# A change to a kernel

A Trainium2 kernel in raw Bass. Each change is traced through the code before it is run; then its result is given, and at the end why.

## The inputs

From the reference program:

~~~python
D_MODEL = 1024
BATCH = 1
SEQ = 256
DEPTH = 2
DEC_BATCH = 8
DEC_SEQ = 1
PAST_LEN = 2048
PAGE_SIZE = 128
N_EVEN = (DEPTH + 1) // 2
N_ODD = DEPTH // 2
MIX_WIDTH = D_MODEL
GLA_HEADS = 4
GLA_VALUE = MIX_WIDTH // 2
GLA_DV = GLA_VALUE // GLA_HEADS
GLA_DK = GLA_DV // 2
GLA_LOWRANK = 16
GATE_NORMALIZER = 16.0
GLA_CHUNK = 64
CONV_CH = MIX_WIDTH - GLA_VALUE
CONV_K = 3
IN0_WIDTHS = (GLA_HEADS * GLA_DK, GLA_HEADS * GLA_DK, GLA_VALUE, GLA_VALUE, GLA_LOWRANK,
              CONV_CH, CONV_CH, CONV_CH)
IN0_DIM = sum(IN0_WIDTHS)
S5_WIDTH = D_MODEL
S5_GROUP = 16
S5_GROUPS = S5_WIDTH // S5_GROUP
S5_STATE = 64
D_FF = 11 * 256
N_EXPERTS = 8
TOP_K = 2
D_FF_EXPERT = 7 * D_MODEL // 2
EPS = 1e-6
kernel_name = "hybrid_gla_shortconv_s5_moe_decode_step"
~~~

The reference program's inputs, by name, type and shape:

~~~text
x_prompt: float32 [1, 256, 1024]
x_sample: float32 [8, 1, 1024]
c_prompt: float32 [1, 1024]
c_sample: float32 [8, 1024]
state_gla: float32 [8, 1, 4, 64, 128]
state_conv: float32 [8, 1, 2, 512]
state_s5_re: float32 [8, 1, 64, 64]
state_s5_im: float32 [8, 1, 64, 64]
w_ada: float32 [2, 1024, 6144]
b_ada: float32 [2, 6144]
g_norm: float32 [2, 4, 1024]
w_in0: float32 [1, 1024, 3088]
w_gate_up: float32 [1, 16, 256]
b_gate_up: float32 [1, 256]
g_head_norm: float32 [1, 128]
w_conv: float32 [1, 3, 512]
w_out0: float32 [1, 1024, 1024]
w_ffn_gate: float32 [1, 1024, 2816]
w_ffn_up: float32 [1, 1024, 2816]
w_ffn_down: float32 [1, 2816, 1024]
w_in1: float32 [1, 1024, 1024]
s5_a_re: float32 [1, 64, 64]
s5_a_im: float32 [1, 64, 64]
s5_log_dt: float32 [1, 64]
s5_b_re: float32 [1, 64, 64, 16]
s5_b_im: float32 [1, 64, 64, 16]
s5_c_re: float32 [1, 64, 16, 64]
s5_c_im: float32 [1, 64, 16, 64]
s5_d: float32 [1, 64, 16]
w_glu: float32 [1, 1024, 2048]
w_router: float32 [1, 1024, 8]
w_exp_gate: float32 [1, 8, 1024, 3584]
w_exp_up: float32 [1, 8, 1024, 3584]
w_exp_down: float32 [1, 8, 3584, 1024]
~~~

## The kernel

This version passes the check below. Parts that the changes do not touch are left out, as marked.

~~~python
from contextlib import ExitStack
import numpy as np
import concourse.bass as bass
from concourse import mybir
ALU = mybir.AluOpType
ACT = mybir.ActivationFunctionType
AX = mybir.AxisListType
F32 = mybir.dt.float32
F32R = mybir.dt.float32r
I32 = mybir.dt.int32
P = 128
D = 1024
KT = D // P
TP = 256
NS = 8
T = TP + NS
NC = 1 + NS
# ... lines 18 to 23 left out
EXPERTS = 8
# ... lines 25 to 28 left out
EPS = 1e-6
# ... lines 30 to 43 left out
TILES, _n = {}, 0
for _name, _count in (("ada0", 12), ("glr", 1), ("in0", N_IN0), ("ada1a", 4), ("gla", H), ("out0", KT),
                      ("ffn", 2 * FT), ("down", KT), ("in1", KT), ("ada1b", 8), ("glu", 2 * KT)):
    TILES[_name] = _n
    _n += _count
GROUPS = [range(i, min(i + 4, FT)) for i in range(0, FT, 4)]
# ... lines 50 to 52 left out
def hybrid_trunk(nc, x_prompt, x_sample, c_prompt, c_sample, state_gla, state_conv, state_s5_re, state_s5_im,
# ... lines 54 to 58 left out
    with ExitStack() as ctx:
        ctx.enter_context(nc.allow_non_contiguous_dma(reason="small vectors and states"))
        def sb(name, shape, dt=F32):
            return ctx.enter_context(nc.sbuf_tensor(name, shape, dt))
        def sem(name):
            return ctx.enter_context(nc.semaphore(name))
        ring = [sb(f"ring{i}", [P, PIECE]) for i in range(RING)]
        w_hi = [sb(f"w_hi{i}", [P, HALF], F32R) for i in range(3)]
        w_lo = [sb(f"w_lo{i}", [P, HALF], F32R) for i in range(3)]
        parts = sb("parts", [P, 2 * KT * T], F32R)
        xT = sb("xT", [P, KT, T])
        hT = sb("hT", [P, KT, T])
        fT = sb("fT", [P, KT, T])
        sq = sb("sq", [P, KT, T])
        rstd = sb("rstd", [P, T])
        modT = [sb(f"modT{i}", [P, 48, NC]) for i in range(2)]
        coefA = [sb(f"coefA{i}", [P, KT, NC]) for i in range(4)]
        coefG = [sb(f"coefG{i}", [P, KT, NC]) for i in range(4)]
        csT = sb("csT", [P, KT, NC])
        vecA = sb("vecA", [P, 96])
        vecB = sb("vecB", [P, 87])
        convT = sb("convT", [P, 4, 2 * NS])
        router_w = sb("router_w", [P, KT, EXPERTS])
        ident = sb("ident", [P, P])
        ones = sb("ones", [P, P])
        mean_d = sb("mean_d", [P, P])
        modrow = sb("modrow", [NC, W])
        half_rows = sb("half_rows", [P, 2])
# ... lines 87 to 92 stand in the diff
        tabi = sb("tabi", [P, 8], I32)
        ARENA = 12608
        arena = sb("arena", [P, ARENA])
        bank = [ctx.enter_context(nc.psum_tensor(f"bank{i}", [P, W], F32)) for i in range(8)]
        row_bank, ms_bank = bank[5], bank[6]
        def tile_bank(n):
            return bank[0 if TILES["ada1b"] <= n < TILES["glu"] else n % 4]
# ... lines 100 to 108 left out
        sq_flat = sq[:, :, :].rearrange("p a b -> p (a b)")
        fT_flat = fT[:, :, :].rearrange("p a b -> p (a b)")
        def bview(ap, shape, *dims):
            for d in dims:
                ap = ap.unsqueeze(d)
            return ap.broadcast_to(shape)
        xrow = view(0, 3, D)
        crow = view(3072, D, rows=NC)
# ... lines 117 to 178 left out
        before = view(9352, P)
# ... lines 180 to 204 left out
        ring_loaded = [sem(f"ring_loaded{i}") for i in range(RING)]
        half_loaded = [sem(f"half_loaded{i}") for i in range(HALVES)]
        c_loaded, vec_loaded, x_loaded, small_loaded, s0_loaded = (
            sem(n) for n in ("c_loaded", "vec_loaded", "x_loaded", "small_loaded", "s0_loaded"))
        consts_ready, v_step, p_step, a_step, t_step = (
# ... lines 210 to 217 stand in the diff
            sem(n) for n in ("tok_full", "tok_copied", "att_full", "att_masked", "ds_full", "s_ready"))
        spread_ready, kv_full, kv_added, mixed_o, mixed_y, conv_u = (
            sem(n) for n in ("spread_ready", "kv_full", "kv_added", "mixed_o", "mixed_y", "conv_u"))
        osq_ready, oms_ready, oinv_ready, orstd_ready = (
            sem(n) for n in ("osq_ready", "oms_ready", "oinv_ready", "orstd_ready"))
        s5_loaded, c_raw_loaded, s5_rows_ready, exp_ready, trig_ready, s5_cols_t, s5_cols = (
            sem(n) for n in ("s5_loaded", "c_raw_loaded", "s5_rows_ready", "exp_ready", "trig_ready", "s5_cols_t",
                             "s5_cols"))
        bb_ready, pads_ready, tr_full, tr_copied = (sem(n) for n in ("bb_ready", "pads_ready", "tr_full", "tr_copied"))
        whole_turns, turn_ready, table_ready, bu_full, bu_used, w_ready, z_ready, xre_ready, xim_ready, y_full, y_used = (
            sem(n) for n in ("whole_turns", "turn_ready", "table_ready", "bu_full", "bu_used", "w_ready", "z_ready",
                             "xre_ready", "xim_ready", "y_full", "y_used"))
        last_copied, gelu_ready, s5_t, s5_out, glu_ready, s5_stored = (
            sem(n) for n in ("last_copied", "gelu_ready", "s5_t", "s5_out", "glu_ready", "s5_stored"))
        logits_full, logits_copied, lg_full, xt_full, xt_copied, moe_consts, lg_ready, sel_ready, pos_full, jobs_ready = (
            sem(n) for n in ("logits_full", "logits_copied", "lg_full", "xt_full", "xt_copied", "moe_consts",
                             "lg_ready", "sel_ready", "pos_full", "jobs_ready"))
        first_half_used, hi_ready, lo_ready = (sem(n) for n in ("first_half_used", "hi_ready", "lo_ready"))
        gath_full, xg_hi_ready, xg_lo_ready, gate_full, up_full, g_ready, h_act_ready, ht_full, ht_hi_ready, ht_lo_ready, down_done = (
            sem(n) for n in ("gath_full", "xg_hi_ready", "xg_lo_ready", "gate_full", "up_full", "g_ready", "h_act_ready",
                             "ht_full", "ht_hi_ready", "ht_lo_ready", "down_done"))
        y_ready, pick_ready, pickw_ready, spread_full, spread_copied, back_full, back_added = (
            sem(n) for n in ("y_ready", "pick_ready", "pickw_ready", "spread_full", "spread_copied",
                             "back_full", "back_added"))
        outs_t, outs_copied, y_stored = sem("outs_t"), sem("outs_copied"), sem("y_stored")
        hid_ready, out_done = sem("hid_ready"), sem("out_done")
# ... lines 244 to 307 left out
                    body(k + EXPERTS)
            return more + EXPERTS
# ... lines 310 to 315 stand in the diff
                sp.dma_start(slot(i), src).then_inc(ring_loaded[i % RING], 16)
            def load(j, h, e, first=False):
                if not first:
                    sp.wait_ge(lo_ready, half_count(j, h - HALVES))
                elif h < 2 * RING:
                    sp.wait_ge(acc_full, used[NPIECES - RING + h // 2])
                else:
                    sp.wait_ge(xt_full, 6)
                kind, c = kinds[h // 2]
                if kind == "down":
                    at = W * c + W // 2 * (h % 2)
                    rows = w_exp_down[0].rearrange("e f n -> (e f) n")[bass.ds(e * FFE + at, W // 2), :]
                    src = rows.rearrange("(k p) n -> p k n", p=P)
                else:
# ... lines 330 to 332 left out
                    src = rows.rearrange("(k p) n -> p k n", p=P)
                to = half_ring[h % HALVES].rearrange("p (k n) -> p k n", n=D if kind == "down" else W)
                sp.dma_start(to, src).then_inc(half_loaded[h % HALVES], 16)
            def job(j, e, after):
# ... lines 337 to 346 left out
            sp.wait_ge(jobs_ready, 2)
# ... lines 348 to 350 left out
            after = expert_of(0)
# ... lines 352 to 356 left out
            njobs = more + EXPERTS
            end = sp.snap(loaded_count(njobs, 0))
            for b in range(3):
                for h in range(3 * b, min(3 * b + 3, HALVES)):
                    sp.wait_ge(half_loaded[h], end)
                sp.wait_ge(outs_copied, 2 * b + 2)
                if b < 2:
                    sp.dma_start(y_prompt[0, P * b:P * b + P, :], x_tok[:, b, :]).then_inc(y_stored, 16)
                else:
                    sp.dma_start(y_sample[:, 0, :], x_tok[0:NS, b, :]).then_inc(y_stored, 16)
            sp.wait_ge(y_stored, 48)
        @block.gpsimd
        def _(pool):
            count = [0]
            def step(ins):
                count[0] += 1
                ins.then_inc(p_step, 1)
                pool.wait_ge(p_step, count[0])
            step(pool.memset(ident[:, :], 0.0))
            pool.affine_select(out=ident[:, :], in_=ident[:, :], compare_op=ALU.not_equal, fill=1.0, base=0,
                               pattern=[[-1, P]], channel_multiplier=1).then_inc(consts_ready, 1)
# ... lines 378 to 383 stand in the diff
            step(pool.affine_select(out=attn_mask, in_=attn_mask, compare_op=ALU.is_ge, fill=0.0, base=0,
                                    pattern=[[1, P]], channel_multiplier=-1))
# ... lines 386 to 404 left out
            pool.wait_ge(acc_free, TILES["in0"] + N_IN0)
# ... lines 406 to 436 left out
            for i, src in enumerate((s5_a_re, s5_a_im)):
                pool.dma_start(s5_rows[:, i, :], src[0].rearrange("(t g) p -> t (g p)", g=2)).then_inc(s5_loaded, 16)
            pool.dma_start(log_dt[:, 0:2], s5_log_dt[0].rearrange("(t g) -> t g", g=2)).then_inc(s5_loaded, 16)
            for i, src in enumerate((s5_b_re, s5_b_im)):
                pool.dma_start(b_raw[:, i, :].rearrange("q (t i) -> q t i", i=16),
                               src[0].rearrange("(t g) p i -> (g p) t i", g=2)).then_inc(s5_loaded, 16)
            for i, src in enumerate((state_s5_re, state_s5_im)):
                pool.dma_start(s_rows[:, i, :].rearrange("q (h n) -> q h n", h=2),
                               src.rearrange("(h s) n (t g) p -> (s n t) h (g p)", h=2, g=2)).then_inc(s5_loaded, 16)
# ... lines 446 to 448 left out
            for i, src in enumerate((s5_c_re, s5_c_im)):
                pool.dma_start(c_raw[:, i, :].rearrange("q (k p) -> q k p", p=64),
                               src[0].rearrange("(k g) i p -> (g i) k p", g=8)).then_inc(c_raw_loaded, 16)
            pool.wait_ge(c_raw_loaded, 32)
            pool.wait_ge(bb_ready, 1)
            pool.wait_ge(acc_full, TILES["down"] + KT)
# ... lines 455 to 490 left out
            pool.wait_ge(glu_ready, KT)
# ... lines 492 to 505 left out
            pool.affine_select(out=valid[:, 2:3], in_=valid[:, 2:3], compare_op=ALU.is_gt, fill=0.0, base=NS,
# ... lines 507 to 512 left out
        def _(act):
            count = [0]
            tile = [0]
            norms = [0]
            def step(ins):
# ... lines 518 to 525 stand in the diff
                            (66, w_conv.rearrange("l j (t p) -> (l j t) p", p=P)),
                            (78, g_head_norm),
                            (79, s5_d.rearrange("l (t g) i -> (l t) (g i)", g=8))):
                act.dma_start(rawB[at:at + src.shape[0], :], src).then_inc(vec_loaded, 16)
            act.dma_start(conv_rows, state_conv.rearrange("s n j c -> (s n j) c")).then_inc(vec_loaded, 16)
            act.dma_start(xrow[:, 0:2, :], x_prompt[0].rearrange("(b p) d -> p b d", p=P)).then_inc(x_loaded, 16)
            act.dma_start(xrow[0:NS, 2, :], x_sample[:, 0, :]).then_inc(x_loaded, 16)
            def evac(out, func=ACT.Copy, rows=P, n=T, **more):
                act.wait_ge(acc_full, tile[0] + 1)
                act.activation(out, tile_bank(tile[0])[0:rows, 0:n], func, **more).then_inc(acc_free, 1)
                tile[0] += 1
            def ada(i):
# ... lines 538 to 548 stand in the diff
                act.wait_ge(xre_ready, j + 1)
                act.wait_ge(xim_ready, j + 1)
                act.activation(s_last[:, :, j], xri[j % 3][:, :, TP - 1], ACT.Copy)
                act.activation(s_out[:, :, :, j], xri[j % 3][:, :, TP:T], ACT.Copy).then_inc(last_copied, 1)
            act.wait_ge(start_t, 1)
            act.activation(csT[:, :, :].rearrange("p k c -> p (k c)"), bank[4][:, 0:KT * NC], ACT.Silu)\
# ... lines 555 to 562 stand in the diff
                    evac(pT[:, t, :], scale=0.125)
                elif OG <= t < CH_H:
                    evac(pT[:, t, :], ACT.Silu)
                else:
                    evac(pT[:, t, :])
            for a in range(2):
                act.wait_ge(z_full, a + 1)
                act.activation(e_pos[:, a, :], bank[6 + a][:, 0:T], ACT.Identity, bias=vecB[:, 64 + a:65 + a])\
# ... lines 571 to 573 left out
            step(act.activation(e_neg, e_neg, ACT.Exp, scale=-1.0))
            act.activation(e_neg, e_neg, ACT.Ln, bias=1.0).then_inc(gate_parts, 1)
            act.wait_ge(b_ready, 1)
            act.activation(e_pos, b_cum, ACT.Exp, scale=1.0 / 16)
            act.activation(e_neg, b_cum, ACT.Exp, scale=-1.0 / 16)
            act.wait_ge(b_ready, 2)
            act.activation(e_dec, e_dec, ACT.Exp, scale=1.0 / 16).then_inc(exps_ready, 1)
            for i in range(4):
                ada(12 + i)
            for h in range(H):
                evac(oT[:, h, :])
            act.wait_ge(acc_free, TILES["gla"] + H)
            act.activation(sq_flat[:, 0:H * T], oT.rearrange("p h t -> p (h t)"), ACT.Square).then_inc(osq_ready, 1)
            act.wait_ge(oinv_ready, 1)
            act.activation(head_rstd, head_rstd, ACT.Sqrt).then_inc(orstd_ready, 1)
# ... lines 589 to 599 stand in the diff
                        act.wait_ge(hid_ready, t - 3)
                    evac(silu_g[:, t % 4, :], ACT.Silu)
                for t in group:
                    evac(up_c[:, t % 4, :])
                if 8 in group:
# ... lines 605 to 609 left out
                    act.activation(R("sin"), R("turns"), ACT.Sin, scale=TWO_PI)
                    step(act.activation(R("cos"), R("turns"), ACT.Abs))
# ... lines 612 to 622 stand in the diff
                act.wait_ge(tr_full, 3 * k + n + 1)
                if n == 0:
# ... lines 625 to 628 left out
            def whole(j):
                if j >= 2:
                    act.wait_ge(table_ready, j - 1)
                step(act.activation(turn[j % 2], steps_t, ACT.Identity, scale=cols[:, 5, j:j + 1], bias=magic[:, :]))
                act.activation(turn[j % 2], turn[j % 2], ACT.Identity, bias=minus_magic[:, :])\
                    .then_inc(whole_turns, 1)
            def table(j):
# ... lines 636 to 638 left out
                    act.wait_ge(xim_ready, j - 2)
                tb = tables[j % 3]
# ... lines 641 to 647 stand in the diff
            for n in range(3):
                copy(0, n)
# ... lines 650 to 653 left out
            for j in range(S5T):
# ... lines 655 to 662 left out
                if j % 4 == 3:
                    ada(16 + j // 4)
# ... lines 665 to 667 left out
            act.activation(hT[:, :, :], hT[:, :, :], ACT.Gelu_apprx_tanh).then_inc(gelu_ready, 1)
# ... lines 669 to 676 left out
            for group in (range(0, 4), range(4, 8)):
                for t in group:
                    evac(fT[:, t, :])
                for t in group:
# ... lines 681 to 690 stand in the diff
                rows = P if n < 4 else NS
                act.wait_ge(xt_full, n + 1)
# ... lines 693 to 706 left out
            def job(j):
                act.activation(act_table[:, :], half_pi[:, :], ACT.Silu)
# ... lines 709 to 711 left out
                for m, (kind, c) in enumerate(kinds):
# ... lines 713 to 724 left out
                            ht_hi(c - 1)
                    if (kind, c) == ("down", NCHK - 2):
# ... lines 727 to 734 stand in the diff
            norms = [0]
            def step(ins):
                count[0] += 1
                ins.then_inc(v_step, 1)
                dve.wait_ge(v_step, count[0])
            def mod_rows(i):
                l, j = divmod(i, 12)
                dve.wait_ge(row_t, i + 1)
                rows = row_bank[:, 36 * (i % 2):36 * (i % 2) + 36].rearrange("p (t c) -> p t c", c=NC)
                b = vecA[:, 48 * l + 4 * j:48 * l + 4 * j + 4]
                dve.tensor_tensor(modT[l][:, 4 * j:4 * j + 4, :], rows, bview(b, [P, 4, NC], 2), ALU.add)\
                    .then_inc(mod_ready, 1)
            def coefs(l, part, which):
                g = [bview(vecB[:, (4 * l + 2 * part + j) * KT:(4 * l + 2 * part + j + 1) * KT], [P, KT, NC], 2)
                     for j in range(2)]
                at = 24 * part
                if which == "pre":
                    step(dve.scalar_tensor_tensor(out=coefA[2 * l + part][:, :, :], in0=modT[l][:, at + 8:at + 16, :],
                                                  scalar=1.0, in1=g[0], op0=ALU.add, op1=ALU.mult))
                else:
                    step(dve.tensor_tensor(coefG[2 * l + part][:, :, :], modT[l][:, at + 16:at + 24, :], g[1],
# ... lines 756 to 782 stand in the diff
            dve.tensor_copy(convT[:, :, :].rearrange("p k r -> p (k r)"), bank[7][:, 288:352]).then_inc(start_copied, 1)
            for k in range(KT):
# ... lines 785 to 792 stand in the diff
            for part in range(2):
                coefs(0, part, "pre")
                coefs(0, part, "post")
# ... lines 796 to 816 left out
            dve.tensor_copy(vs_tok, bank[4][0:NS, :]).then_inc(tok_copied, 1)
            mod_rows(12)
            dve.wait_ge(tok_full, 4)
            dve.tensor_copy(ks_tok, bank[6][0:NS, 0:256]).then_inc(tok_copied, 1)
# ... lines 821 to 823 left out
            for b in range(2):
                dve.wait_ge(att_full, b + 1)
                dve.tensor_tensor(attn[:, b, :].rearrange("p (h i) -> p h i", i=P),
                                  bank[6 + b][:, :].rearrange("p (h i) -> p h i", i=P),
                                  bview(attn_mask, [P, H, P], 1), ALU.mult).then_inc(att_masked, 1)
            for c in range(NCH):
                src = bank[(4, 6, 7, 4)[c]]
# ... lines 831 to 849 left out
            for h in range(H):
# ... lines 851 to 853 left out
                dve.tensor_tensor(spread_v[:, h % 2, :, :], bview(vs_tok[:, P * h:P * h + P], [NS, NS, P], 1),
                                  bview(ident[0:NS, 0:NS], [NS, NS, P], 2), ALU.mult).then_inc(spread_ready, 1)
                for u in range(2):
# ... lines 857 to 859 left out
                    part = s0[rows, 4 * u:4 * u + 4, h // 2, :]
                    dve.tensor_tensor(part, part, bank[(6, 7, 4)[n % 3]][rows, :].rearrange("p (s v) -> p s v", v=P),
                                      ALU.add).then_inc(kv_added, 1)
            dve.wait_ge(oms_ready, 1)
            for h in range(H):
                src = bank[5][:, 128:128 + T] if h == 3 else bank[(6, 7, 4)[h]][:, 0:T]
                ins = dve.tensor_scalar(head_rstd[:, h, :], src, 1.0 / P, EPS, ALU.mult, ALU.add)
            step(ins)
            dve.reciprocal(head_rstd, head_rstd).then_inc(oinv_ready, 1)
            dve.wait_ge(orstd_ready, 1)
            step(dve.tensor_tensor(oT, oT, head_rstd, ALU.mult))
# ... lines 871 to 877 stand in the diff
            def prepare(part):
                V = dve
                if part == 0:
                    V.wait_ge(exp_ready, 1)
                    dt = bview(log_dt[:, 2:4], [S5T, 2, 64], 2)
# ... lines 883 to 893 left out
                    step(V.reciprocal(R("den"), R("den")))
# ... lines 895 to 908 left out
            for t in range(FT):
                group = GROUPS[t // 4]
                dve.wait_ge(acc_free, TILES["ffn"] + group[0] + len(group) + t + 1)
# ... lines 912 to 919 left out
            f = [bview(cols[:, 3 + i, :], [P, S5T, 16], 2) for i in range(2)]
# ... lines 921 to 930 left out
            ab = [bview(cols[:, 1 + i, :], [P, NS, S5T], 1) for i in range(2)]
# ... lines 932 to 936 left out
            dve.tensor_tensor(s_in[:, 0, :, :], s_in[:, 0, :, :], s_out[:, 0, :, :], ALU.subtract)
            dve.tensor_tensor(s_in[:, 1, :, :], s_in[:, 1, :, :], s_out[:, 1, :, :], ALU.add).then_inc(s5_cols, 1)
# ... lines 939 to 945 stand in the diff
                dve.wait_ge(whole_turns, j + 1)
                t = turn[j % 2]
# ... lines 948 to 978 left out
            def s5_y(k):
                dve.wait_ge(y_full, 4 * k + 4)
                dve.scalar_tensor_tensor(out=hT[:, k, :], in0=uT[:, k, :], scalar=vecB[:, 79 + k:80 + k],
                                         in1=bank[6][:, 0:T], op0=ALU.mult, op1=ALU.add).then_inc(y_used, 1)
            rest(0)
            rest(1)
# ... lines 985 to 998 stand in the diff
            mod_rows(22)
            mod_rows(23)
# ... lines 1001 to 1003 left out
            coefs(1, 1, "post")
            for t in range(KT):
# ... lines 1006 to 1012 stand in the diff
            dve.wait_ge(lg_full, 1)
            dve.tensor_copy(lg[:, 0:2, :], bank[7][:, 0:16].rearrange("q (b e) -> q b e", e=EXPERTS))
            step(dve.tensor_copy(lg[0:NS, 2, :], bank[7][0:NS, 16:24]))
            by_e = lambda x: x.rearrange("q (b e) f -> q b e f", e=EXPERTS)
            mine, other = bview(lg, [P, 3, EXPERTS, EXPERTS], 3), bview(lg, [P, 3, EXPERTS, EXPERTS], 2)
# ... lines 1018 to 1020 left out
            dve.tensor_tensor(ex, lg, bview(m_tok, [P, 3, EXPERTS], 2), ALU.subtract).then_inc(lg_ready, 1)
            step(dve.tensor_tensor(by_e(cmp_b), by_e(cmp_b), bview(earlier, [P, 3, EXPERTS, EXPERTS], 1), ALU.mult))
# ... lines 1023 to 1027 left out
            step(dve.tensor_tensor(sel, sel, bview(valid, [P, 3, EXPERTS], 2), ALU.mult))
            dve.tensor_reduce(d_tok, comb, AX.X, ALU.add).then_inc(sel_ready, 1)
            dve.wait_ge(sel_ready, 1)
            step(dve.reciprocal(d_tok, d_tok))
            step(dve.tensor_tensor(d_tok, d_tok, valid, ALU.mult))
            step(dve.tensor_tensor(comb, comb, bview(d_tok, [P, 3, EXPERTS], 2), ALU.mult))
# ... lines 1034 to 1077 left out
            def back(j, pair):
                for k in range(2 * pair, 2 * pair + 2):
                    dve.wait_ge(back_full, KT * j + k + 1)
                    dve.tensor_tensor(fT[:, k, :], fT[:, k, :], bank[7 - k % 2][:, 0:T], ALU.add).then_inc(back_added, 1)
# ... lines 1082 to 1113 left out
            njobs = for_jobs(dve, job)
# ... lines 1115 to 1123 left out
        def _(pe):
            tile = [0]
            piece = [0]
            norms = [0]
            def mm(out, lhsT, rhs, start, stop):
                return pe.matmul(out, lhsT, rhs, start=start, stop=stop, skip_group_check=True)
            count = [0]
            def step(ins):
                count[0] += 1
                ins.then_inc(t_step, 1)
                pe.wait_ge(t_step, count[0])
            def next_tile():
                n = tile[0]
                if TILES["ada1b"] <= n <= TILES["glu"]:
                    pe.wait_ge(acc_free, n)
                elif n >= 4:
                    pe.wait_ge(acc_free, n - 3)
                tile[0] += 1
                return tile_bank(n)
# ... lines 1143 to 1147 left out
            def product(out, w, c, src, kts, first, last):
                for j, k in enumerate(kts):
                    ins = mm(out, w[:, j, c:c + P], src[:, k, :], first and j == 0, last and j == len(kts) - 1)
                return ins
            def ada_part(w, out, ks):
                for k in ks:
                    ins = mm(out[0:NC, :], csT[:, k, :], w[:, k, :], k == 0, k == KT - 1)
                if k == KT - 1:
                    ins.then_inc(acc_full, 1)
            def ada(i):
                ada_part(next_piece(), next_tile(), range(KT))
            def ada_rows(i):
                l_tile = (TILES["ada0"] + i) if i < 12 else (TILES["ada1a"] + i - 12 if i < 16 else TILES["ada1b"] + i - 16)
                pe.wait_ge(acc_free, l_tile + 1)
                if i:
                    pe.wait_ge(mod_ready, i)
                for q in range(4):
# ... lines 1165 to 1187 stand in the diff
            for k in range(4):
# ... lines 1189 to 1216 stand in the diff
            for a in range(2):
                mm(bank[6 + a][:, 0:T], gate_up_w[:, P * a:P * a + P], pT[0:LOWRANK, GLR, :], True, True)\
# ... lines 1219 to 1224 left out
            for h in range(H):
                ins = pe.transpose(bank[4][0:NS, P * h:P * h + P], pT[:, V + h, TP:T], ident[:, :])
            ins.then_inc(tok_full, 1)
            for i in range(2):
                ada(12 + i)
            ada_rows(12)
            pe.wait_ge(tok_copied, 1)
            for a in range(2):
                ins = pe.transpose(bank[6][0:NS, P * a:P * a + P], pT[:, K_ + a, TP:T], ident[:, :])
# ... lines 1234 to 1265 left out
            for n in range(2 * H):
# ... lines 1267 to 1272 left out
                mm(bank[(6, 7, 4)[n % 3]][:, :], ks_tok[:, P * (h // 2):P * (h // 2) + P],
                   spread_v[:, h % 2, 4 * u:4 * u + 4, :].rearrange("p s v -> p (s v)"), True, True).then_inc(kv_full, 1)
            pe.wait_ge(kv_added, 2 * H)
            for h in range(H):
                out = next_tile()
                rows, a = slice(64 * (h % 2), 64 * (h % 2) + 64), h // 2
                for b in range(2):
                    mm(out[:, P * b:P * b + P], v_tok[:, b, P * h:P * h + P], attn[:, b, P * h:P * h + P], b == 0, False)
                for c in range(1, NCH):
                    mm(out[:, CH * c:CH * c + CH], s_chunk[rows, c - 1, a, :], pT[rows, Q + a, CH * c:CH * c + CH],
                       False, False)
                for s in range(NS):
                    ins = mm(out[:, TP + s:TP + s + 1], s0[rows, s, a, :], pT[rows, Q + a, TP + s:TP + s + 1],
                             False, s == NS - 1)
                ins.then_inc(acc_full, 1)
            pe.wait_ge(osq_ready, 1)
            for h in range(H):
                out = bank[5][:, 128:128 + T] if h == 3 else bank[(6, 7, 4)[h]][:, 0:T]
                ins = mm(out, ones[:, :], sq_flat[:, T * h:T * h + T], True, True)
# ... lines 1292 to 1306 stand in the diff
                        ins = pe.transpose(bank[7][:, S5T * i:S5T * i + S5T], s5_rows[:, ROWS.index(name), :],
                                           ident[0:S5T, 0:S5T])
# ... lines 1309 to 1314 left out
            for i in range(4):
                outs = [next_tile()[:, 0:T] for _ in range(2)]
                for half in range(2):
# ... lines 1318 to 1320 left out
                        pe.wait_ge(hid_ready, kts[-1] + 1)
                    for j, out in enumerate(outs):
# ... lines 1323 to 1332 stand in the diff
                    pe.wait_ge(tr_copied, 3 * k + n)
                src = bb_pad.rearrange("q a b -> q (a b)") if n == 0 else c_pad[:, n - 1, :]
                for i in range(2 if n == 0 else 4):
                    ins = pe.transpose(bank[7][:, P * i:P * i + P], src[:, P * i:P * i + P], ident[:, :])
                ins.then_inc(tr_full, 1)
            def bu(j):
# ... lines 1339 to 1344 left out
                for i in range(2):
                    ins = mm(bank[1 + 2 * (j % 2) + i][:, 0:T], bbt[rows, k % 2, i, :], uT[rows, k, :], True, True)
# ... lines 1347 to 1359 left out
            pe.wait_ge(acc_free, TILES["in1"] + KT)
# ... lines 1361 to 1363 left out
            for j in range(S5T + 2):
# ... lines 1365 to 1370 left out
                if j < S5T:
                    if j % 4 == 0:
                        ada_w, ada_out = next_piece(), next_tile()
                    ada_part(ada_w, ada_out, range(2 * (j % 4), 2 * (j % 4) + 2))
                    if j % 4 == 2 and j > 4:
                        ada_rows(15 + j // 4)
            ada_rows(23)
# ... lines 1378 to 1388 left out
            pe.wait_ge(gelu_ready, 1)
            pe.wait_ge(s5_out, 2)
# ... lines 1391 to 1398 stand in the diff
                b, cols_ = n // 2, slice(P * (n // 2), min(P * (n // 2) + P, T))
                rows = cols_.stop - cols_.start
                for q in range(4):
                    ins = pe.transpose(bank[n % 4][0:rows, P * q:P * q + P], src[:, 4 * (n % 2) + q, cols_], ident[:, :])
                ins.then_inc(full, 1)
            for n in range(4):
                token_rows(hT, n, xt_full)
            pe.wait_ge(logits_copied, 1)
            for b in range(3):
                rows = P if b < 2 else NS
# ... lines 1409 to 1411 left out
            for n in range(4, 6):
                pe.wait_ge(xt_copied, n - 3)
                token_rows(hT, n, xt_full)
            pe.wait_ge(sel_ready, 1)
            for b in range(3):
                out = bank[7][:, EXPERTS * b:EXPERTS * b + EXPERTS]
                for a in range(b + 1):
                    mm(out, (before if a == b else ones[:, :]), sel[:, a, :], a == 0, a == b)
# ... lines 1420 to 1431 left out
            def back(j, pair):
                for k in range(2 * pair, 2 * pair + 2):
                    if k >= 2:
                        pe.wait_ge(back_added, KT * j + k - 1)
                    mm(bank[7 - k % 2][:, 0:T], y_job[:, k // 4, P * (k % 4):P * (k % 4) + P], spread, True, True)\
                        .then_inc(back_full, 1)
            def job(j):
# ... lines 1439 to 1460 left out
                def down(c):
# ... lines 1462 to 1477 left out
                for c in range(1, NCHK):
# ... lines 1479 to 1481 left out
                    if c == 1:
                        pe.wait_ge(back_added, KT * j + KT)
                    turn_h(c - 1)
                    hidden("up", c, up_full)
                    down(c - 1)
                    if c == 3:
                        pe.wait_ge(pickw_ready, j + 1)
                        for b in range(3):
                            rows = P if b < 2 else NS
# ... lines 1491 to 1496 left out
                down(NCHK - 1)
# ... lines 1498 to 1500 left out
            njobs = for_jobs(pe, job)
            pe.wait_ge(xg_lo_ready, 2 * njobs + 2)
            pe.wait_ge(y_ready, njobs)
            for pair in range(KT // 2):
# ... lines 1505 to 1512 stand in the diff
_INS = ["x_prompt", "x_sample", "c_prompt", "c_sample", "state_gla", "state_conv", "state_s5_re", "state_s5_im",
        "w_ada", "b_ada", "g_norm", "w_in0", "w_gate_up", "b_gate_up", "g_head_norm", "w_conv", "w_out0",
        "w_ffn_gate", "w_ffn_up", "w_ffn_down", "w_in1", "s5_a_re", "s5_a_im", "s5_log_dt", "s5_b_re", "s5_b_im",
        "s5_c_re", "s5_c_im", "s5_d", "w_glu", "w_router", "w_exp_gate", "w_exp_up", "w_exp_down"]
_OUTS = [((1, TP, D), "float32"), ((NS, 1, D), "float32"), ((1, 1, 4, 64, 128), "float32"),
         ((1, 1, 2, 512), "float32"), ((1, 1, 64, 64), "float32"), ((1, 1, 64, 64), "float32"),
         ((NS, 1, 4, 64, 128), "float32"), ((NS, 1, 2, 512), "float32"), ((NS, 1, 64, 64), "float32"),
         ((NS, 1, 64, 64), "float32")]
# ... lines 1521 to 1537 left out
~~~

## The check

Each version is built for the chip and then run in the instruction-level simulator with its race detector on. The run must end, and the outputs must be finite and agree with the reference within bounds. A version can fail by a data race, a semaphore race, a deadlock, NaN or inf, wrong values, a read of memory that it has not written, or a refusal by the build. The simulator fills memory that was never written with NaN and refuses most reads of bytes that still belong to an earlier tile.

## Change 1, to the kernel above

~~~diff
--- before.py
+++ after.py
@@ -87,6 +87,7 @@
         group_rows = sb("group_rows", [P, 8])
         minus_group_rows = sb("minus_group_rows", [P, 8])
         half_pi = sb("half_pi", [P, 1])
+        eps = sb("eps", [P, 1])
         act_table = sb("act_table", [P, 1])
         magic = sb("magic", [P, 1])
         minus_magic = sb("minus_magic", [P, 1])
@@ -210,8 +211,8 @@
             sem(n) for n in ("consts_ready", "v_step", "p_step", "a_step", "t_step"))
         start_t, start_copied, cs_ready = (sem(n) for n in ("start_t", "start_copied", "cs_ready"))
         acc_full, acc_free, row_t, mod_ready = (sem(n) for n in ("acc_full", "acc_free", "row_t", "mod_ready"))
-        sq_ready, ms_ready, inv_ready, rstd_ready, h_ready, x_ready = (
-            sem(n) for n in ("sq_ready", "ms_ready", "inv_ready", "rstd_ready", "h_ready", "x_ready"))
+        sq_ready, ms_ready, root_ready, scaled_ready, h_ready, x_ready = (
+            sem(n) for n in ("sq_ready", "ms_ready", "root_ready", "scaled_ready", "h_ready", "x_ready"))
         z_full, z_copied, gate_parts, b_ready, exps_ready, kd_ready, qk_ready = (
             sem(n) for n in ("z_full", "z_copied", "gate_parts", "b_ready", "exps_ready", "kd_ready", "qk_ready"))
         tok_full, tok_copied, att_full, att_masked, ds_full, s_ready = (
@@ -310,6 +311,8 @@
         block = ctx.enter_context(nc.Block())
         @block.sync
         def _(sp):
+            sp.dma_start(crow[0:1, :], c_prompt).then_inc(c_loaded, 16)
+            sp.dma_start(crow[1:NC, :], c_sample).then_inc(c_loaded, 16)
             for i, (src, k, n) in enumerate(pieces):
                 if i >= RING:
                     sp.wait_ge(acc_full, used[i - RING])
@@ -378,6 +381,7 @@
             pool.memset(ones[:, :], 1.0)
             pool.memset(mean_d[:, :], 1.0 / D)
             pool.memset(half_pi[:, :], HALF_PI)
+            pool.memset(eps[:, :], EPS)
             pool.memset(magic[:, :], MAGIC)
             pool.memset(minus_magic[:, :], -MAGIC).then_inc(consts_ready, 1)
             step(pool.memset(attn_mask, 1.0))
@@ -518,8 +522,6 @@
                 count[0] += 1
                 ins.then_inc(a_step, 1)
                 act.wait_ge(a_step, count[0])
-            act.dma_start(crow[0:1, :], c_prompt).then_inc(c_loaded, 16)
-            act.dma_start(crow[1:NC, :], c_sample).then_inc(c_loaded, 16)
             act.dma_start(rawA, b_ada.rearrange("l (t p) -> (l t) p", p=P)).then_inc(vec_loaded, 16)
             for at, src in ((0, g_norm.rearrange("l j (t p) -> (l j t) p", p=P)),
                             (64, b_gate_up.rearrange("l (t p) -> (l t) p", p=P)),
@@ -538,11 +540,27 @@
                 if i:
                     act.wait_ge(row_t, i)
                 evac(modrow[:, :], rows=NC, n=W)
-            def norm(src):
-                act.activation(sq[:, :, :], src[:, :, :], ACT.Square).then_inc(sq_ready, 1)
+            def square(k, src):
+                act.activation(sq[:, k, :], src, ACT.Square).then_inc(sq_ready, 1)
+            def evac_f(k):
+                act.wait_ge(acc_full, tile[0] + 1)
+                square(k, tile_bank(tile[0])[:, 0:T])
+                evac(fT[:, k, :])
+            def root():
+                act.activation(act_table[:, :], half_pi[:, :], ACT.Sqrt)
+                act.wait_ge(ms_ready, norms[0] + 1)
+                act.activation(rstd[:, :], ms_bank[:, 0:T], ACT.Sqrt, bias=eps[:, :]).then_inc(root_ready, 1)
                 norms[0] += 1
-                act.wait_ge(inv_ready, norms[0])
-                act.activation(rstd[:, :], rstd[:, :], ACT.Sqrt).then_inc(rstd_ready, 1)
+            def squares_of_x(n):
+                for k in range(KT):
+                    act.wait_ge(x_ready, KT * n + k + 1)
+                    square(k, xT[:, k, :])
+            def affine(l, part, n):
+                A, B = coefA[2 * l + part], modT[l][:, 24 * part:24 * part + 8, :]
+                for k in range(KT):
+                    act.wait_ge(scaled_ready, KT * n + k + 1)
+                    act.activation(hT[:, k, 0:TP], sq[:, k, 0:TP], ACT.Identity, scale=A[:, k, 0:1],
+                                   bias=B[:, k, 0:1]).then_inc(h_ready, 1)
             def R(name):
                 return s5_rows[:, ROWS.index(name), :]
             def last_states(j):
@@ -555,8 +573,12 @@
                 .then_inc(cs_ready, 1)
             for i in range(12):
                 ada(i)
-            act.wait_ge(x_ready, 1)
-            norm(xT)
+                if i == 6:
+                    for k in range(KT):
+                        act.wait_ge(start_copied, k + 2)
+                        square(k, xT[:, k, :])
+            root()
+            affine(0, 0, 0)
             evac(pT[0:LOWRANK, GLR, :], rows=LOWRANK)
             for t in range(N_IN0):
                 if t < K_:
@@ -589,11 +611,11 @@
             act.wait_ge(kv_added, 2 * H)
             act.wait_ge(out_done, 16 * 12)
             for t in range(KT):
-                evac(fT[:, t, :])
-            act.wait_ge(acc_free, TILES["out0"] + KT)
-            norm(fT)
-            act.wait_ge(x_ready, 2)
-            norm(xT)
+                evac_f(t)
+            root()
+            squares_of_x(0)
+            root()
+            affine(0, 1, 1)
             for group in GROUPS:
                 for t in group:
                     if t >= 4:
@@ -612,11 +634,11 @@
                     act.activation(R("cos"), R("cos"), ACT.Sin, scale=-TWO_PI, bias=half_pi[0:S5T, :])\
                         .then_inc(trig_ready, 1)
             for t in range(KT):
-                evac(fT[:, t, :])
-            act.wait_ge(acc_free, TILES["down"] + KT)
-            norm(fT)
-            act.wait_ge(x_ready, 3)
-            norm(xT)
+                evac_f(t)
+            root()
+            squares_of_x(1)
+            root()
+            affine(1, 0, 2)
             for t in range(KT):
                 evac(uT[:, t, :])
             def copy(k, n):
@@ -641,7 +663,6 @@
                 step(act.activation(tb[:, 0, :], turn[j % 2], ACT.Abs))
                 act.activation(tb[:, 0, :], tb[:, 0, :], ACT.Sin, scale=-TWO_PI, bias=half_pi[:, :])
                 act.activation(tb[:, 1, :], turn[j % 2], ACT.Sin, scale=TWO_PI).then_inc(table_ready, 1)
-            act.wait_ge(h_ready, 3)
             act.wait_ge(s5_cols, 1)
             act.wait_ge(consts_ready, 5)
             act.wait_ge(s5_cols, 2)
@@ -681,10 +702,13 @@
                     if t >= 4:
                         act.wait_ge(glu_ready, t - 3)
                     evac(zg_sig[:, t % 4, :], ACT.Sigmoid)
-            act.wait_ge(glu_ready, KT)
-            norm(fT)
-            act.wait_ge(x_ready, 4)
-            norm(xT)
+                for t in group:
+                    act.wait_ge(glu_ready, t + 1)
+                    square(t, fT[:, t, :])
+            root()
+            squares_of_x(2)
+            root()
+            affine(1, 1, 3)
             act.wait_ge(logits_full, 1)
             act.activation(logits_t, bank[7][0:EXPERTS, 0:T], ACT.Copy).then_inc(logits_copied, 1)
             for n in range(6):
@@ -727,8 +751,10 @@
                         ht_hi(NCHK - 1)
                         xg_hi(j + 1)
             njobs = for_jobs(act, job)
-            act.wait_ge(back_added, KT * njobs + KT)
-            norm(fT)
+            for k in range(KT):
+                act.wait_ge(back_added, KT * njobs + k + 1)
+                square(k, fT[:, k, :])
+            root()
         @block.vector
         def _(dve):
             count = [0]
@@ -756,27 +782,34 @@
                                            ALU.mult))
             def inverse():
                 norms[0] += 1
-                dve.wait_ge(ms_ready, norms[0])
-                step(dve.tensor_scalar(rstd[:, :], ms_bank[:, 0:T], EPS, None, ALU.add))
-                dve.reciprocal(rstd[:, :], rstd[:, :]).then_inc(inv_ready, 1)
-                dve.wait_ge(rstd_ready, norms[0])
+                dve.wait_ge(root_ready, norms[0])
+                step(dve.reciprocal(rstd[:, :], rstd[:, :]))
+            wide_rstd = bview(rstd[:, TP:T], [P, KT, NS], 1)
             def pre(l, part):
                 inverse()
                 A, B = coefA[2 * l + part], modT[l][:, 24 * part:24 * part + 8, :]
-                step(dve.tensor_tensor(sq[:, :, :], xT[:, :, :], bview(rstd[:, :], [P, KT, T], 1), ALU.mult))
+                step(dve.tensor_tensor(sq[:, :, TP:T], xT[:, :, TP:T], wide_rstd, ALU.mult))
+                step(dve.tensor_tensor(sq[:, :, TP:T], sq[:, :, TP:T], A[:, :, 1:NC], ALU.mult))
+                dve.tensor_tensor(hT[:, :, TP:T], sq[:, :, TP:T], B[:, :, 1:NC], ALU.add)
                 for k in range(KT):
-                    dve.tensor_scalar(hT[:, k, 0:TP], sq[:, k, 0:TP], A[:, k, 0:1], B[:, k, 0:1], ALU.mult, ALU.add)
-                step(dve.tensor_tensor(hT[:, :, TP:T], sq[:, :, TP:T], A[:, :, 1:NC], ALU.mult))
-                dve.tensor_tensor(hT[:, :, TP:T], hT[:, :, TP:T], B[:, :, 1:NC], ALU.add).then_inc(h_ready, 1)
+                    dve.tensor_tensor(sq[:, k, 0:TP], xT[:, k, 0:TP], rstd[:, 0:TP], ALU.mult).then_inc(scaled_ready, 1)
             def post(l, part):
                 inverse()
                 G = coefG[2 * l + part]
-                step(dve.tensor_tensor(sq[:, :, :], fT[:, :, :], bview(rstd[:, :], [P, KT, T], 1), ALU.mult))
+                step(dve.tensor_tensor(sq[:, :, TP:T], fT[:, :, TP:T], wide_rstd, ALU.mult))
+                step(dve.tensor_tensor(sq[:, :, TP:T], sq[:, :, TP:T], G[:, :, 1:NC], ALU.mult))
+                dve.tensor_tensor(xT[:, :, TP:T], xT[:, :, TP:T], sq[:, :, TP:T], ALU.add)
+                def scaled(k):
+                    count[0] += 1
+                    dve.tensor_tensor(sq[:, k, 0:TP], fT[:, k, 0:TP], rstd[:, 0:TP], ALU.mult).then_inc(v_step, 1)
+                    return count[0]
+                done = scaled(0)
                 for k in range(KT):
+                    after = scaled(k + 1) if k + 1 < KT else None
+                    dve.wait_ge(v_step, done)
                     dve.scalar_tensor_tensor(out=xT[:, k, 0:TP], in0=sq[:, k, 0:TP], scalar=G[:, k, 0:1],
-                                             in1=xT[:, k, 0:TP], op0=ALU.mult, op1=ALU.add)
-                step(dve.tensor_tensor(sq[:, :, TP:T], sq[:, :, TP:T], G[:, :, 1:NC], ALU.mult))
-                dve.tensor_tensor(xT[:, :, TP:T], xT[:, :, TP:T], sq[:, :, TP:T], ALU.add).then_inc(x_ready, 1)
+                                             in1=xT[:, k, 0:TP], op0=ALU.mult, op1=ALU.add).then_inc(x_ready, 1)
+                    done = after
             dve.wait_ge(start_t, 2)
             dve.tensor_copy(vecA[:, :], bank[7][:, 96:192])
             dve.tensor_copy(vecB[:, :], bank[7][:, 192:279])
@@ -785,8 +818,6 @@
                 dve.wait_ge(start_t, 3 + k)
                 ins = dve.tensor_copy(xT[:, k, :], bank[(6, 4)[k % 2]][:, 0:T])
                 ins.then_inc(start_copied, 1)
-            dve.wait_ge(start_copied, 1 + KT)
-            dve.engine_nop().then_inc(x_ready, 1)
             for i in range(12):
                 mod_rows(i)
             dve.wait_ge(mod_ready, 12)
@@ -871,7 +902,6 @@
             dve.scalar_tensor_tensor(out=hT[:, 0:H, :], in0=oT, scalar=vecB[:, 78:79], in1=pT[:, OG:OG + 4, :],
                                      op0=ALU.mult, op1=ALU.mult).then_inc(mixed_o, 1)
             post(0, 0)
-            dve.wait_ge(x_ready, 2)
             pre(0, 1)
             def R(name):
                 return s5_rows[:, ROWS.index(name), :]
@@ -939,7 +969,6 @@
             post(0, 1)
             dve.wait_ge(mod_ready, 16)
             coefs(1, 0, "pre")
-            dve.wait_ge(x_ready, 3)
             pre(1, 0)
             dve.wait_ge(s5_cols, 2)
             def rest(j):
@@ -985,14 +1014,14 @@
             for j in range(S5T + 1):
                 if j < S5T:
                     turn_back(j)
+                if j >= 6 and j % 4 == 2:
+                    s5_y(j // 4 - 1)
                 if j:
                     scans(j - 1)
                 if j + 2 < S5T:
                     rest(j + 2)
                 if j:
                     rotate_im(j - 1)
-                if j >= 6 and j % 4 == 2:
-                    s5_y(j // 4 - 1)
                 if j % 4 == 1 and j >= 9:
                     mod_rows(14 + j // 4)
             s5_y(KT - 1)
@@ -1006,7 +1035,6 @@
                 dve.wait_ge(acc_free, TILES["glu"] + 4 * (t // 4) + 4 + t + 1)
                 dve.tensor_tensor(fT[:, t, :], fT[:, t, :], zg_sig[:, t % 4, :], ALU.mult).then_inc(glu_ready, 1)
             post(1, 0)
-            dve.wait_ge(x_ready, 4)
             pre(1, 1)
             dve.memset(fT[:, :, :], 0.0)
             dve.wait_ge(moe_consts, 1)
@@ -1165,23 +1193,33 @@
                     at = 36 * (i % 2) + NC * q
                     ins = pe.transpose(row_bank[:, at:at + NC], modrow[:, P * q:P * q + P], ident[0:NC, 0:NC])
                 ins.then_inc(row_t, 1)
-            def mean_square():
-                norms[0] += 1
-                pe.wait_ge(sq_ready, norms[0])
-                for k in range(KT):
+            def mean_square(ks=range(KT)):
+                for k in ks:
+                    pe.wait_ge(sq_ready, KT * norms[0] + k + 1)
                     ins = mm(ms_bank[:, 0:T], mean_d[:, :], sq[:, k, :], k == 0, k == KT - 1)
-                ins.then_inc(ms_ready, 1)
-            def dense(tiles, src, n_k=KT):
+                if KT - 1 in ks:
+                    ins.then_inc(ms_ready, 1)
+                    norms[0] += 1
+            def dense(tiles, src, sublayer=None, squares=False):
                 for t in range(tiles):
                     if t % 4 == 0:
                         w = next_piece()
-                    ins = product(next_tile()[:, 0:T], w, P * (t % 4), src, range(n_k), True, True)
+                    out = next_tile()[:, 0:T]
+                    for k in range(KT):
+                        if t == 0 and sublayer is not None:
+                            pe.wait_ge(h_ready, KT * sublayer + k + 1)
+                        ins = mm(out, w[:, k, P * (t % 4):P * (t % 4) + P], src[:, k, :], k == 0, k == KT - 1)
                     ins.then_inc(acc_full, 1)
+                    if squares and t:
+                        mean_square([t - 1])
             pe.wait_ge(consts_ready, 2)
             pe.wait_ge(c_loaded, 32)
             for k in range(KT):
                 ins = pe.transpose(bank[4][:, NC * k:NC * k + NC], crow[:, P * k:P * k + P], ident[0:NC, 0:NC])
             ins.then_inc(start_t, 1)
+            pe.wait_ge(cs_ready, 1)
+            ada(0)
+            ada(1)
             pe.wait_ge(vec_loaded, 16 * 7)
             pe.transpose(bank[7][:, 96:192], rawA, ident[0:96, 0:96])
             pe.transpose(bank[7][:, 192:279], rawB, ident[0:87, 0:87])
@@ -1189,28 +1227,29 @@
                 ins = pe.transpose(bank[7][:, 288 + 16 * k:304 + 16 * k], conv_rows[:, P * k:P * k + P],
                                    ident[0:16, 0:16])
             ins.then_inc(start_t, 1)
+            ada_rows(0)
+            for i in range(2, 5):
+                ada(i)
+                ada_rows(i - 1)
             pe.wait_ge(x_loaded, 32)
             for k in range(KT):
                 if k >= 2:
                     pe.wait_ge(start_copied, k)
-                if k == 1:
-                    pe.wait_ge(cs_ready, 1)
                 out = bank[(6, 4)[k % 2]]
                 for b in range(2):
                     pe.transpose(out[:, P * b:P * b + P], xrow[:, b, P * k:P * k + P], ident[:, :])
                 pe.transpose(out[:, TP:T], xrow[0:NS, 2, P * k:P * k + P], ident[0:NS, 0:NS]).then_inc(start_t, 1)
-            pe.wait_ge(cs_ready, 1)
-            for i in range(12):
+            for i in range(5, 12):
                 ada(i)
-                if i:
-                    ada_rows(i - 1)
+                ada_rows(i - 1)
+                if i == 9:
+                    pe.wait_ge(start_copied, 1 + KT)
+                    mean_square()
             ada_rows(11)
-            pe.wait_ge(start_copied, 1 + KT)
-            mean_square()
-            pe.wait_ge(h_ready, 1)
             pe.wait_ge(small_loaded, 48)
             out = next_tile()
             for k in range(KT):
+                pe.wait_ge(h_ready, k + 1)
                 ins = mm(out[0:LOWRANK, 0:T], glr_w[:, k, :], hT[:, k, :], k == 0, k == KT - 1)
             ins.then_inc(acc_full, 1)
             dense(N_IN0, hT)
@@ -1292,15 +1331,19 @@
             ins.then_inc(oms_ready, 1)
             pe.wait_ge(mixed_o, 1)
             pe.wait_ge(mixed_y, 1)
-            dense(KT, hT)
+            dense(KT, hT, squares=True)
+            mean_square([KT - 1])
             mean_square()
-            mean_square()
-            pe.wait_ge(h_ready, 2)
             for group in GROUPS:
                 for _ in ("gate", "up"):
                     w = next_piece()
                     for t in group:
-                        product(next_tile()[:, 0:T], w, P * (t % 4), hT, range(KT), True, True).then_inc(acc_full, 1)
+                        out = next_tile()[:, 0:T]
+                        for k in range(KT):
+                            if t == 0:
+                                pe.wait_ge(h_ready, KT + k + 1)
+                            ins = mm(out, w[:, k, P * (t % 4):P * (t % 4) + P], hT[:, k, :], k == 0, k == KT - 1)
+                        ins.then_inc(acc_full, 1)
                 if 16 in group:
                     pe.wait_ge(s5_rows_ready, 3)
                     for i, name in enumerate(("mag", "abre", "abim", "fre", "fim", "turns", "hi", "lo")):
@@ -1323,10 +1366,11 @@
                         ins = product(out, w, P * j, hid, kts, half == 0, half == 1)
                         if half == 1:
                             ins.then_inc(acc_full, 1)
+                if i:
+                    mean_square([2 * i - 2, 2 * i - 1])
+            mean_square([KT - 2, KT - 1])
             mean_square()
-            mean_square()
-            pe.wait_ge(h_ready, 3)
-            dense(KT, hT)
+            dense(KT, hT, sublayer=2)
             def tr(k, n):
                 pe.wait_ge(pads_ready, k + 1)
                 if k or n:
@@ -1391,8 +1435,8 @@
             dense(2 * KT, hT)
             mean_square()
             mean_square()
-            pe.wait_ge(h_ready, 4)
             for k in range(KT):
+                pe.wait_ge(h_ready, 3 * KT + k + 1)
                 ins = mm(bank[7][0:EXPERTS, 0:T], router_w[:, k, :], hT[:, k, :], k == 0, k == KT - 1)
             ins.then_inc(logits_full, 1)
             def token_rows(src, n, full):
@@ -1505,8 +1549,8 @@
                 back(njobs, pair)
             pe.wait_ge(back_added, KT * njobs + KT)
             mean_square()
-            pe.wait_ge(x_ready, 5)
             for n in range(6):
+                pe.wait_ge(x_ready, 3 * KT + 4 * (n % 2) + 4)
                 if n >= 4:
                     pe.wait_ge(outs_copied, n - 3)
                 token_rows(xT, n, outs_t)
~~~

### Trace

1. The hunks, in order.
 - New SBUF tensor `eps` [P,1].
 - Semaphores `inv_ready`, `rstd_ready` become `root_ready`, `scaled_ready`.
 - The two `crow` DMAs move from ACT to SP, still on `c_loaded`.
 - Pool memsets `eps`.
 - ACT: `norm` becomes `square`, `evac_f`, `root`, `squares_of_x`, `affine`; `sq_ready`, `h_ready` and `x_ready` now count per k.
 - ACT start: squares of x after `ada(6)`, then `root`, `affine`. Four later norm sites and the last one are redone the same way; a `h_ready` wait goes.
 - DVE: `inverse`, `pre`, `post` are rewritten over `sq`, `xT`, `hT`, `rstd`; the nop on `x_ready` and three `x_ready` waits go; `s5_y` moves ahead of `scans`.
 - PE: `mean_square` takes ks, `dense` takes sublayer and squares. At the start, `ada(0)`, `ada(1)`, `ada_rows(0)` and a loop over 2..4 now stand before the x transposes; 5..11 stand after. Later waits go per k, and the output transposes wait on `x_ready` 28 or 32.

2. `eps` and the DMAs. Pool writes `eps` under that name in program order before the memset that increments `consts_ready`, and operand [P,1] fp32 is a legal per-partition bias for ACTIVATE. SP issues two DMAs of 16 each, and PE waits `c_loaded` for 32, the full total of both. The full increment means that the data landed, as the Trainium skill's DMA page says. These two close.

3. The PE start, walked by value. PE waits `consts_ready` 2 and `c_loaded` 32, transposes c into bank 4 and makes `start_t` 1. ACT waits `start_t` 1, computes Silu from bank 4 and raises `cs_ready` to 1. PE then runs `ada(0)` in bank 0 and `ada(1)` in bank 1; tiles 0 and 1 need no `acc_free`. `acc_full` reaches 2. Then `vec_loaded` 112, the bank 7 transposes, `start_t` 2. No bank is shared with ACT's evacuations of banks 0 and 1. Is SP able to supply the pieces? The first pieces, i < RING, need no wait, and later ones need only `acc_full`; nothing there depends on x.

4. `ada_rows(0)`: `pe.wait_ge(acc_free, l_tile + 1)` is 1, met when ACT evacuates tile 0 into `modrow`. `if i:` skips the `mod_ready` wait. Four transposes into bank 5 follow and `row_t` becomes 1. ACT's `ada(1)` waits `row_t` 1, then evacuates tile 1, so `acc_free` is 2. This trip runs.

5. Trip i = 2 of the new loop. `ada(2)` takes tile 2, bank 2, with no wait; `acc_full` 3. `ada_rows(1)` waits `acc_free` 2, met in step 4. Next, `if i: pe.wait_ge(mod_ready, i)` is a wait for `mod_ready` >= 1. Who increments it by then?

6. The only printed increment is in DVE's `mod_rows`: `.then_inc(mod_ready, 1)`. DVE's order at the start is: `dve.wait_ge(start_t, 2)`, copies of `vecA`, `vecB`, `convT` (`start_copied` 1), then the loop over k with `dve.wait_ge(start_t, 3 + k)` and the `xT` copy. Only after all eight trips comes `for i in range(12): mod_rows(i)`. The diff removes two lines between these loops but moves neither loop. Lines 782 to 792 are all visible, so no hidden `mod_rows(0)` stands in front.

7. Who raises `start_t` to 3? The x transposes on PE: `pe.transpose(out[:, TP:T], xrow[0:NS, 2, ...], ...).then_inc(start_t, 1)`, whose first trip comes after `ada_rows(0)`, the loop for 2..4 and `pe.wait_ge(x_loaded, 32)`. PE's stream is stuck in `ada_rows(1)` ahead of them. The count so far is 1 from c and 1 from the vectors, hence 2. DVE needs 3.

8. The cycle: PE waits for `mod_ready` 1 with `start_t` at 2; DVE waits for `start_t` 3 with `mod_ready` at 0. Could ACT break it? ACT is in `ada(2)`, waiting `row_t` 2, which is `ada_rows(1)` itself, and increments neither semaphore. Pool's printed start concerns constants, and SP only streams pieces. In the code before the change the x transposes preceded every `ada_rows`, so DVE was through its copies by then; the new order removes that.

9. Could something else be flagged before this point? `csT` is read by `ada(0)` after `cs_ready` 1. Bank 7 is read by DVE after `start_t` 2, which follows all its transposes. Bank 5 is written once, and `mod_rows(0)` has not yet read it. `modrow` is rewritten by ACT only after `row_t` 1. `start_t` is incremented by PE alone, in order, so no wait can be met by a foreign increment. The arena overlap of `crow` and `xrow` is none: three rows of D end at 3072, where `crow` starts. `rawA`, `rawB` and `conv_rows` offsets are in left-out lines, and their DMAs are unchanged.

10. The remaining places, briefly. The `post` pipeline: `scaled(k + 1)` writes another k of `sq`, and the `x_ready` increment comes from the instruction that last reads `sq` k, so ACT's square over it is ordered. `rstd` is rewritten by `root` only after `ms_ready`, which follows all of the post's reads or the eight `scaled_ready`. Final `x_ready` reaches 4 * 8 = 32 against waits of 28 and 32. `sq_ready` per norm is 8, matching `KT * norms[0] + k + 1`; `mean_square([t - 1])` raises `norms` only when k = 7 is included. `s5_y` reads bank 6 earlier than before, ordered by `y_full`; the PE lines that produce it for j + 2 are left out, but the run never arrives there.

11. Forecast: the per-k handshakes look consistent, but the new start order makes PE wait for `mod_ready` 1 ahead of the transposes that DVE must consume before it can raise it. The wait cannot be met on any schedule, and it stands at the very start, so a hang is expected before any value is compared.

Verdict before the run: it deadlocks (chance of passing: 2 in 100).

### Result

The version deadlocked.

~~~text
DeadlockException: Deadlock detected!
simulate(): machine quiescent with 63 timeline(s) still parked — deadlock:
  core 0 I-1073: parked on SemWait { wait: SyncWait { sync_type: semaphore, id: 124, ant_name: Some("acc_free"), wait_mode: sem_ge_imm, wait_value: Some(37), wait_reg: None }, receive_overhead_ns: 35 }
  core 0 I-1462: parked on SemWait { wait: SyncWait { sync_type: semaphore, id: 125, ant_name: Some("row_t"), wait_mode: sem_ge_imm, wait_value: Some(2), wait_reg: None }, receive_overhead_ns: 4 }
  core 0 I-3125: parked on SemWait { wait: SyncWait { sync_type: semaphore, id: 120, ant_name: Some("start_t"), wait_mode: sem_ge_imm, wait_value: Some(3), wait_reg: None }, receive_overhead_ns: 7 }
[cut]
~~~

## Trying a fix

Steps 5 to 8 found it: the DVE wait for `start_t` 3 and the ACT wait for `row_t` 2 are the message's I-3125 and I-1462. DVE must release row banks before the x copies; its first `mod_rows` then also needs the finished `vecA` copy, hence a wait for `start_copied` 1.

~~~diff
--- before.py
+++ after.py
@@ -815,9 +815,12 @@
             dve.tensor_copy(vecB[:, :], bank[7][:, 192:279])
             dve.tensor_copy(convT[:, :, :].rearrange("p k r -> p (k r)"), bank[7][:, 288:352]).then_inc(start_copied, 1)
+            dve.wait_ge(start_copied, 1)
+            for i in range(4):
+                mod_rows(i)
             for k in range(KT):
                 dve.wait_ge(start_t, 3 + k)
                 ins = dve.tensor_copy(xT[:, k, :], bank[(6, 4)[k % 2]][:, 0:T])
                 ins.then_inc(start_copied, 1)
-            for i in range(12):
+            for i in range(4, 12):
                 mod_rows(i)
             dve.wait_ge(mod_ready, 12)
~~~

`ada_rows(1)` to `ada_rows(4)` need `mod_ready` 1 to 4, and four early `mod_rows` supply them from `row_t` 1 to 4, all raised before the x transposes. `ada_rows(5)` needs 5, which follows the copies. The total stays 12. The main risk is a second fault that the hang hid, in the per-k norms or the moved `s5_y`, whose producers are partly left out; the printed counts agree. Chance of passing: 80 in 100.

The patched version passed the check.

The pass confirms that the cycle is gone and that no second fault shows in the simulator; the patched version was not run on a chip. The patch cures the fault and undoes no line of the change. PE needs only `mod_ready` 3 before x, so the fourth early `mod_rows` is spare: it puts that one ahead of the x copies. Neither it nor the added `start_copied` wait was tested alone.

## Why change 1 failed

The rule comes from the code: each engine's stream runs in order, so two waits on two engines hang when each needs an increment that stands behind the other. Before the change the x transposes preceded every `ada_rows`, so none of DVE's copies needed an increment that stood behind PE's first wait for `mod_ready`. The printed part of the message shows the waits of DVE and ACT; PE's wait for `mod_ready` 1 is read from the code. A chip would hang as well (not run).

The trace in hindsight. The forecast was right, and the cycle that steps 5 to 8 derive holds. Only the remark in step 8 that before the change "DVE was through its copies by then" says too much: PE could reach its first `mod_ready` wait while DVE was still copying, and that wait would then be met later. Step 1 is false in "Four later norm sites and the last one": the diff redoes three later sites (out0, down, glu) and the last. Step 10's per-k counts were never reached by the failing run; the patched version has the same lines and passed. The `s5_y` doubt and the offsets in step 9 rested on left-out lines, and that pass shows no fault from them in the simulator.

To carry over. When work is moved ahead of other work on one engine's stream, list each wait inside the moved block and check that the engine which satisfies it does not first wait, directly or through other engines, for an increment that the block now precedes.
